# A change to a kernel

A Trainium2 kernel in raw Bass. Each change is traced through the code before it is run; then its result is given, and at the end why.

## The inputs

From the reference program:

~~~python
D_MODEL = 1024
BATCH = 1
SEQ = 256
DEPTH = 2
MOBA_HEADS = 8
MOBA_HEAD_DIM = 64
MOBA_WIDTH = MOBA_HEADS * MOBA_HEAD_DIM
MOBA_BLOCK = 256
MOBA_TOPK = 3
ROPE_THETA = 10000.0
RET_HEADS = 4
RET_QK_DIM = 128
RET_V_DIM = 256
RET_QK_WIDTH = RET_HEADS * RET_QK_DIM
RET_V_WIDTH = RET_HEADS * RET_V_DIM
RET_CHUNK = 256
PEER_N_KEYS = 128
PEER_N_EXPERTS = PEER_N_KEYS * PEER_N_KEYS
PEER_HEADS = 8
PEER_KEY_DIM = 256
PEER_TOPK = 16
PEER_TOKEN_CHUNK = 128
DN_ALPHA = (2.0 * DEPTH) ** 0.25
DN_BETA = (8.0 * DEPTH) ** -0.25
LN_EPS = 1e-5
NEG = -1e30
IN_SIZES = (MOBA_WIDTH, MOBA_WIDTH, MOBA_WIDTH, RET_QK_WIDTH, RET_QK_WIDTH, RET_V_WIDTH, RET_V_WIDTH, D_MODEL, D_MODEL)
IN_WIDTH = sum(IN_SIZES)
SPLIT_POINTS = tuple(int(v) for v in np.cumsum(IN_SIZES)[:-1])
kernel_name = 'hybrid_moba_retnet_peer_deepnorm'
_drawn_inputs = setup_inputs
def setup_inputs(seed: int = 0) -> dict:
    key = jax.random.key(seed)
    ks = jax.random.split(key, 14)
    f32 = jnp.float32
    offsets = np.concatenate([[0], np.cumsum(IN_SIZES)])
    col_scale = np.ones((IN_WIDTH,), np.float32)
    col_scale[offsets[2]:offsets[3]] = DN_BETA
    col_scale[offsets[5]:offsets[6]] = DN_BETA
    x = jax.random.normal(ks[0], (BATCH, SEQ, D_MODEL), f32)
    w_in = jax.random.normal(ks[1], (DEPTH, D_MODEL, IN_WIDTH), f32) * (D_MODEL ** -0.5) * jnp.asarray(col_scale)
    w_moba_out = jax.random.normal(ks[2], (DEPTH, MOBA_WIDTH, D_MODEL), f32) * (MOBA_WIDTH ** -0.5) * DN_BETA
    w_ret_out = jax.random.normal(ks[3], (DEPTH, RET_V_WIDTH, D_MODEL), f32) * (RET_V_WIDTH ** -0.5) * DN_BETA
    w_out = jax.random.normal(ks[4], (DEPTH, D_MODEL, D_MODEL), f32) * (D_MODEL ** -0.5) * DN_BETA
    ln1_g = 1.0 + 0.02 * jax.random.normal(ks[5], (DEPTH, D_MODEL), f32)
    ln1_b = 0.02 * jax.random.normal(ks[6], (DEPTH, D_MODEL), f32)
    peer_w_query = jax.random.normal(ks[7], (DEPTH, D_MODEL, PEER_HEADS * PEER_KEY_DIM), f32) * (D_MODEL ** -0.5)
    peer_sub_keys = jax.random.normal(ks[8], (DEPTH, 2, PEER_N_KEYS, PEER_KEY_DIM // 2), f32) * ((PEER_KEY_DIM // 2) ** -0.5)
    peer_u = jax.random.normal(ks[9], (DEPTH, PEER_N_EXPERTS, D_MODEL), f32) * (D_MODEL ** -0.5)
    peer_v = jax.random.normal(ks[10], (DEPTH, PEER_N_EXPERTS, D_MODEL), f32) * DN_BETA
    ln2_g = 1.0 + 0.02 * jax.random.normal(ks[11], (DEPTH, D_MODEL), f32)
    ln2_b = 0.02 * jax.random.normal(ks[12], (DEPTH, D_MODEL), f32)
    return {'x': x, 'w_in': w_in, 'w_moba_out': w_moba_out, 'w_ret_out': w_ret_out, 'w_out': w_out,
            'ln1_g': ln1_g, 'ln1_b': ln1_b, 'peer_w_query': peer_w_query, 'peer_sub_keys': peer_sub_keys,
            'peer_u': peer_u, 'peer_v': peer_v, 'ln2_g': ln2_g, 'ln2_b': ln2_b}
def setup_inputs(seed=0):
    import zlib
    import numpy as np
    out = dict(_drawn_inputs(seed))
    spreads = {}
    factors = {}
    for name, (base, spread) in spreads.items():
        noise = np.random.default_rng([zlib.crc32(name.encode()), seed]).standard_normal(out[name].shape)
        drawn = base * np.exp(spread * noise) if base else spread * noise
        out[name] = __import__('jax').numpy.asarray(drawn.astype(out[name].dtype))
    for name, factor in factors.items():
        out[name] = (out[name] * factor).astype(out[name].dtype)
    return out
~~~

## The kernel

This version passes the check below. Parts that the changes do not touch are left out, as marked.

~~~python
from contextlib import ExitStack
import concourse.bass as bass
from concourse import mybir
F32 = mybir.dt.float32
I32 = mybir.dt.int32
U32 = mybir.dt.uint32
ALU = mybir.AluOpType
ACT = mybir.ActivationFunctionType
AX_X = mybir.AxisListType.X
P = 128
D = 1024
KD = D // P
SEQ = 256
NT = SEQ // P
DEPTH = 2
IN_WIDTH = 6656
BLK = 512
MH, MD = 8, 64
RH, RK, RV = 4, 128, 256
PH, PK, NKEY, NSEL = 8, 128, 128, 16
NEXP = NKEY * NKEY
ALPHA = (2.0 * DEPTH) ** 0.25
EPS = 1e-5
SCALE = MD ** -0.5
GELU_C = 0.7978845608028654
GELU_A = 0.044715
LOWEST = -3.0e38
HEADS = NT * PH
UNITS = ([("in", n) for n in range(IN_WIDTH // BLK)]
         + [("moba", 0), ("ret", 0), ("moba", 1), ("ret", 1), ("out", 0), ("out", 1), ("keys", 0)]
         + [("query", n) for n in range(4)])
W_RING = 3
UNIT = KD * BLK
assert len(UNITS) % W_RING == 0
U_RING = 8
DIAGS = 4
IDX_BUFS = 3
assert (HEADS - 1) % IDX_BUFS == 0
D_FILLS = ([(b, t) for b in ("q_a", "k_a", "q_r") for t in range(NT)]
           + [("s0", g) for g in range(2)] + [("s1", g) for g in range(4)]
           + [("k_r", t) for t in range(NT)]
           + [("sc0", g) for g in range(2)] + [("sc1", g) for g in range(2)]
           + [(b, t) for b in ("g_r0", "g_r1") for t in range(NT)]
           + [("ya", t) for t in range(NT)]
           + [("yr", t, g) for t in range(NT) for g in range(2)]
           + [("br", hf, w, g) for hf in range(2) for g in range(2) for w in range(2)]
           + [("mix", hf, t) for hf in range(2) for t in range(NT)])
A_FILLS = ([("xT", t, g) for t in range(NT) for g in range(2)]
           + [("v_a", t) for t in range(NT)]
           + [(b, t) for b in ("qaT", "kaT") for t in range(NT)]
# ... lines 51 to 57 left out
ND, NA = len(D_FILLS), len(A_FILLS)
assert ND % 4 == 0 and NA % 4 == 0
CONSTS = {}
# ... lines 61 to 65 left out
N_CONST = _at
def build(nc, x, w_in, w_moba_out, w_ret_out, w_out, ln1_g, ln1_b, peer_w_query, peer_sub_keys,
          peer_u, peer_v, ln2_g, ln2_b, consts, out):
    ctx = ExitStack()
    with ctx:
        def sb(name, cols, dt=F32):
            return ctx.enter_context(nc.sbuf_tensor(name, [P, cols], dt))
        def sem(name):
            return ctx.enter_context(nc.semaphore(name))
        const_sb = sb("const_sb", N_CONST)
# ... lines 76 to 84 left out
        t512 = sb("t512", BLK)
        small = sb("small", 512)
        def const(name):
            o, w = CONSTS[name]
            return const_sb[:, o:o + w]
        ident, alpha_i, mask = const("ident"), const("alpha_i"), const("mask")
# ... lines 91 to 96 left out
        def cut(whole, sizes):
            at, parts = 0, []
            for s in sizes:
                parts.append(whole[:, at:at + s])
                at += s
            assert at <= whole.shape[-1]
            return parts
        va, vr, gr, gT, p0, p1, pT0, pT1 = cut(
            arena, (NT * 512, NT * D, NT * D, 2 * KD * SEQ, MH * P, MH * SEQ, MH * SEQ, MH * P))
# ... lines 106 to 108 left out
        gT = gT.rearrange("p (k s) -> p k s", s=SEQ)
# ... lines 110 to 114 left out
        xs = x_sb[:, :].rearrange("p (t n) -> p t n", t=NT)
        xT = xT_sb[:, :].rearrange("p (k s) -> p k s", k=KD)
        mergedT = merged_sb[:, :].rearrange("p (k s) -> p k s", k=KD)
# ... lines 118 to 120 left out
        yaT = ya_sb[:, :].rearrange("p (c s) -> p c s", s=SEQ)
        yrT = yr_sb[:, :].rearrange("p (c s) -> p c s", s=SEQ)
# ... lines 123 to 126 left out
        qT_ring, key_T, diags, cur, cur2 = cut(merged_sb, (2 * SEQ, 2 * NKEY, DIAGS * P, 2 * NKEY, 2 * NKEY))
        qT_ring = qT_ring.rearrange("p (r s) -> p r s", r=2)
        key_T = key_T.rearrange("p (q k) -> p q k", q=2)
# ... lines 130 to 138 left out
        stats = stats.rearrange("p (n c) -> p n c", c=6)
        mv = mv.rearrange("p (n c) -> p n c", c=2)
# ... lines 141 to 148 left out
        banks = ctx.enter_context(nc.psum_tensor("banks", [P, 8, BLK], F32))
        acc = banks[:, 4:6, :]
        x_ps = banks[:, 6:8, :].rearrange("p a n -> p (a n)")
        def d_bank(*name):
            return banks[:, D_FILLS.index(name) % 4, :]
        def a_bank(*name):
            return banks[:, 4 + A_FILLS.index(name) % 4, :]
        const_in = sem("const_in")
        lnp_in = sem("lnp_in")
        w_in_sem = [sem(f"w_arrived{s}") for s in range(W_RING)]
        w_used = sem("w_used")
        d_full, d_used = sem("d_full"), sem("d_used")
        a_full, a_used = sem("a_full"), sem("a_used")
# ... lines 162 to 166 left out
        q_full, q_used = sem("q_full"), sem("q_used")
        s_full, s_used = sem("s_full"), sem("s_used")
# ... lines 169 to 184 left out
        v_flat = peer_v.rearrange("l e d -> (l e) d")
        def unit(kind, n):
            k = UNITS.index((kind, n))
            tile = w_ring[:, (k % W_RING) * UNIT:(k % W_RING + 1) * UNIT]
            if kind == "moba":
                return tile[:, 0:4 * BLK].rearrange("p (k n) -> p k n", k=4)
            if kind == "keys":
                return tile[:, 0:2 * PK].rearrange("p (q d) -> p q d", q=2)
            return tile.rearrange("p (k n) -> p k n", k=KD)
        def rot_slot(src, t):
            return {"q_a": 0, "k_a": 2, "q_r": 0, "k_r": 2}[src] + t
        def head_of(t, g, c):
            return g + 2 * c if t == 0 else 4 * (g // 2) + g % 2 + 2 * c
        block = ctx.enter_context(nc.Block())
        @block.sync
        def _(sp):
            sp.dma_start(xs, x[0].rearrange("(t p) n -> p t n", p=P)).then_inc(const_in, 16)
            sp.dma_start(const_sb[:, :], consts).then_inc(const_in, 16)
            with sp.Fori(0, DEPTH) as l:
                for k, (kind, n) in enumerate(UNITS):
                    cols = slice(n * BLK, (n + 1) * BLK)
                    if kind == "keys":
                        src = peer_sub_keys[l].rearrange("q k d -> k q d")
                    else:
                        w = {"in": w_in, "moba": w_moba_out, "ret": w_ret_out, "out": w_out,
                             "query": peer_w_query}[kind]
                        src = w[l, :, cols].rearrange("(k p) n -> p k n", p=P)
                    sp.wait_ge(w_used, l * len(UNITS) + k + 1)
                    sp.dma_start(unit(kind, n), src).then_inc(w_in_sem[k % W_RING], 16)
            for t in range(NT):
                sp.wait_ge(ln2_done, NT * (DEPTH - 1) + t + 2)
                sp.dma_start(out[0, t * P:(t + 1) * P, :], xs[:, t, :]).then_inc(out_done, 16)
            sp.wait_ge(out_done, 16 * NT)
        @block.gpsimd
        def _(pool):
            def u_gather(i, b, j):
                pool.wait_ge(u_used, i * NSEL + j + 1)
                pool.sem_inc(order, 1)
                pool.indirect_dma_start(u_rows[:, j % U_RING, :], None, u_flat,
                                        bass.IndirectOffsetOnAxis(ap=idx[b][:, j:j + 1], axis=0)
                                        ).then_inc(u_in[j % U_RING], 16)
            def v_gather(i, b, j):
                pool.wait_ge(v_used, i * NSEL + j + 1)
                pool.sem_inc(order, 1)
                pool.indirect_dma_start(v_rows[:, j % U_RING, :], None, v_flat,
                                        bass.IndirectOffsetOnAxis(ap=idx[b][:, j:j + 1], axis=0)
                                        ).then_inc(v_in[j % U_RING], 16)
            def take(i, b):
                pool.wait_ge(sel_done, i + 1)
                pool.sem_inc(order, 1)
                pool.tensor_copy(idx[b], idx_next).then_inc(idx_moved, 1)
                pool.wait_ge(idx_moved, i + 1)
                pool.sem_inc(idx_taken, 1)
            with pool.Fori(0, DEPTH) as l:
                take(l * HEADS, 0)
                for j in range(NSEL):
                    u_gather(l * HEADS, 0, j)
                with pool.Fori(1, HEADS, IDX_BUFS) as h:
                    for step in range(IDX_BUFS):
                        b = (1 + step) % IDX_BUFS
                        i = l * HEADS + h + step
                        take(i, b)
                        for j in range(NSEL):
                            u_gather(i, b, j)
                            v_gather(i - 1, (b - 1) % IDX_BUFS, j)
                for j in range(NSEL):
                    v_gather(l * HEADS + HEADS - 1, (HEADS - 1) % IDX_BUFS, j)
        @block.tensor
        def _(pe):
# ... lines 254 to 256 left out
            with pe.Fori(0, DEPTH) as l:
                def unit_in(kind, n):
                    k = UNITS.index((kind, n))
                    pe.wait_ge(w_in_sem[k % W_RING], l * (16 * len(UNITS) // W_RING) + 16 * (k // W_RING + 1))
                    return unit(kind, n)
                def d_start(*name):
                    pe.wait_ge(d_used, l * ND + D_FILLS.index(name) + 1)
                    return d_bank(*name)
                def a_start(*name):
                    pe.wait_ge(a_used, l * NA + A_FILLS.index(name) + 1)
                    return a_bank(*name)
                def d_ready(*name):
                    pe.wait_ge(d_used, l * ND + D_FILLS.index(name) + 5)
                def a_ready(*name):
                    pe.wait_ge(a_used, l * NA + A_FILLS.index(name) + 5)
                def transposes(tiles, bank):
                    for c, tile in enumerate(tiles):
                        last = pe.transpose(bank[:, c * P:(c + 1) * P], tile, ident)
                    return last
# ... lines 276 to 283 left out
                def block_(kind, n, name):
                    w = unit_in("in", n)
                    start, full = (d_start, d_full) if kind == "d" else (a_start, a_full)
                    for t in range(NT):
                        bank = start(name, t)
                        for k in range(KD):
                            last = pe.matmul(bank, xT[:, k, t * P:(t + 1) * P], w[:, k, :],
                                             start=(k == 0), stop=(k == KD - 1))
                        last.then_inc(full, 1)
                    pe.wait_ge(full, fills(full, name))
                    pe.sem_inc(w_used, 1)
                def fills(full, name):
                    if full is d_full:
                        return l * ND + D_FILLS.index((name, NT - 1)) + 1
                    return l * NA + A_FILLS.index((name, NT - 1)) + 1
                def qk_transposes(src, dst):
                    for t in range(NT):
                        d_ready(src, t)
                        bank = a_start(dst, t)
                        r = rot_slot(src, t)
                        transposes([rot[:, r, c * P:(c + 1) * P] for c in range(4)], bank).then_inc(a_full, 1)
# ... lines 305 to 381 left out
                for b in range(4):
                    w = unit_in("in", 9 + b)
                    for g in range(2):
# ... lines 385 to 390 left out
                        last.then_inc(a_full, 1)
                    pe.wait_ge(a_full, l * NA + A_FILLS.index(("gate", b, 1)) + 1)
                    pe.sem_inc(w_used, 1)
                d_ready("yr", 1, 1)
# ... lines 395 to 398 left out
                                   bank).then_inc(a_full, 1)
                a_ready("yrT", 1, 1)
                for hf in range(2):
                    wm, wr = unit_in("moba", hf), unit_in("ret", hf)
                    for g in range(2):
                        for which, (w, y, kk) in enumerate(((wm, yaT, 4), (wr, yrT, KD))):
                            bank = d_start("br", hf, g, which)
                            for c in range(2):
                                col = (2 * g + c) * P
                                for k in range(kk):
                                    last = pe.matmul(bank[:, c * SEQ:(c + 1) * SEQ], w[:, k, col:col + P],
                                                     y[:, k, :], start=(k == 0), stop=(k == kk - 1))
                            last.then_inc(d_full, 1)
                    pe.wait_ge(d_full, l * ND + D_FILLS.index(("br", hf, 1, 1)) + 1)
                    pe.sem_inc(w_used, 2)
                d_ready("br", 1, 1, 1)
                for hf in range(2):
                    w = unit_in("out", hf)
                    for t in range(NT):
                        bank = d_start("mix", hf, t)
                        for k in range(KD):
                            last = pe.matmul(bank, mergedT[:, k, t * P:(t + 1) * P], w[:, k, :],
                                             start=(k == 0), stop=(k == KD - 1))
                        last.then_inc(d_full, 1)
                    pe.wait_ge(d_full, l * ND + D_FILLS.index(("mix", hf, 1)) + 1)
                    pe.sem_inc(w_used, 1)
                for t in range(NT):
                    pe.wait_ge(ln1_done, l * NT + t + 1)
                    for g in range(2):
                        bank = a_start("x1T", t, g)
                        transposes([xs[:, t, (4 * g + c) * P:(4 * g + c + 1) * P] for c in range(4)],
                                   bank).then_inc(a_full, 1)
                nq = 2 + 2 * PH
                keys = unit_in("keys", 0)
                for q in range(2):
                    pe.wait_ge(q_used, l * nq + q + 1)
                    pe.transpose(banks[:, q, 0:NKEY], keys[:, q, :], ident).then_inc(q_full, 1)
                pe.wait_ge(q_full, l * nq + 2)
                pe.sem_inc(w_used, 1)
                a_ready("x1T", 1, 1)
                def queries(hp):
                    w = unit_in("query", hp // 4)
                    pe.wait_ge(q_used, l * nq + 2 + hp + 1)
                    for k in range(KD):
                        last = pe.matmul(banks[:, hp % 2, 0:SEQ], w[:, k, (hp % 4) * P:(hp % 4 + 1) * P],
                                         xT[:, k, :], start=(k == 0), stop=(k == KD - 1))
                    last.then_inc(q_full, 1)
                    if hp % 4 == 3:
                        pe.wait_ge(q_full, l * nq + 2 + hp + 1)
                        pe.sem_inc(w_used, 1)
                def head_scores(hp):
                    pe.wait_ge(q_used, l * nq + 2 + hp + 3)
                    pe.wait_ge(s_used, l * (2 * PH + 2) + hp + 1)
                    for c in range(NT):
                        last = pe.matmul(banks[:, 2 + hp % 2, c * NKEY:(c + 1) * NKEY],
                                         qT_ring[:, hp % 2, c * P:(c + 1) * P], key_T[:, hp % 2, :],
                                         start=True, stop=True)
                    last.then_inc(s_full, 1)
                for hp in range(2 * PH):
                    queries(hp)
                    if hp >= 1:
                        head_scores(hp - 1)
                head_scores(2 * PH - 1)
                for c in range(NT):
                    pe.wait_ge(acc_free, l * NT + c + 1)
                    for hf in range(2):
                        pe.matmul(acc[:, hf, :], alpha_i, xs[:, c, hf * BLK:(hf + 1) * BLK], start=True, stop=False)
                    def sum_head(i, closes=False):
                        for j in range(NSEL):
                            pe.wait_ge(diag_done, i * NSEL + j + 2)
                            pe.wait_ge(v_in[j % U_RING], i * (16 * NSEL // U_RING) + 16 * (j // U_RING + 1))
                            for hf in range(2):
                                last = pe.matmul(acc[:, hf, :], diags[:, j % DIAGS, :],
                                                 v_rows[:, j % U_RING, hf * BLK:(hf + 1) * BLK],
                                                 start=False, stop=closes and j == NSEL - 1)
                            last.then_inc(v_used, 1)
# ... lines 475 to 478 left out
        def _(act):
# ... lines 480 to 482 left out
            act.sem_inc(fexp_done, 1)
            act.sem_inc(diag_done, 1)
            act.wait_ge(const_in, 32)
            with act.Fori(0, DEPTH) as l:
                def a_wait(*name):
                    act.wait_ge(a_full, l * NA + A_FILLS.index(name) + 1)
                    return a_bank(*name)
                def copy(dst, src, sem_):
                    act.activation(dst, src, ACT.Copy).then_inc(sem_, 1)
                def four(bank):
                    return bank.rearrange("p (c s) -> p c s", c=4)
                act.wait_ge(ln2_done, l * NT + 1)
                for n, prm in enumerate((ln1_g, ln1_b, ln2_g, ln2_b)):
                    act.dma_start(lnp[:, n, :], prm[l].partition_broadcast(P)).then_inc(lnp_in, 16)
                for t in range(NT):
                    for g in range(2):
                        copy(xT[:, 4 * g:4 * g + 4, t * P:(t + 1) * P], four(a_wait("xT", t, g)), a_used)
                for t in range(NT):
                    copy(va[:, t, :], a_wait("v_a", t), a_used)
                for dst, name in ((qaT, "qaT"), (kaT, "kaT")):
                    for t in range(NT):
                        copy(dst[:, :, t * P:(t + 1) * P], four(a_wait(name, t)), a_used)
                for t, p in ((0, p0), (1, p1)):
                    act.wait_ge(max_ready, l * NT + t + 1)
# ... lines 507 to 512 left out
                for dst, name in ((qrT, "qrT"), (krT, "krT")):
                    for t in range(NT):
                        copy(dst[:, :, t * P:(t + 1) * P], four(a_wait(name, t)), a_used)
                for g in range(2):
                    copy(pT0[:, 4 * g:4 * g + 4, 0:P], four(a_wait("pT0", g)), a_used)
                for g in range(4):
                    bank = four(a_wait("pT1", g))
                    act.activation(pT0[:, 2 * g:2 * g + 2, P:SEQ], bank[:, 0::2, :], ACT.Copy)
                    copy(pT1[:, 2 * g:2 * g + 2, :], bank[:, 1::2, :], a_used)
                for hf in range(2):
                    for t in range(NT):
                        act.wait_ge(d_full, l * ND + D_FILLS.index((f"g_r{hf}", t)) + 1)
                        act.activation(gr[:, t, hf * BLK:(hf + 1) * BLK], d_bank(f"g_r{hf}", t), ACT.Tanh,
                                       scale=0.5).then_inc(th_ready, 1)
                for t in range(NT):
                    for g in range(2):
                        copy(yaT[:, 2 * g:2 * g + 2, t * P:(t + 1) * P],
                             four(a_wait("yaT", t, g))[:, 0:2, :], a_used)
                for b in range(4):
                    for g in range(2):
                        bank = a_wait("gate", b, g)
                        act.activation(gT[:, 4 * b + 2 * g:4 * b + 2 * g + 2, :],
                                       bank.rearrange("p (c s) -> p c s", c=2), ACT.Tanh,
                                       scale=0.5).then_inc(a_used, 1)
                for name, dst in (("yrT", yrT), ("x1T", xT)):
                    for t in range(NT):
                        for g in range(2):
                            copy(dst[:, 4 * g:4 * g + 4, t * P:(t + 1) * P], four(a_wait(name, t, g)), a_used)
                nq = 2 + 2 * PH
                for q in range(2):
                    act.wait_ge(q_full, l * nq + q + 1)
                    copy(key_T[:, q, :], banks[:, q, 0:NKEY], q_used)
                by_head = scores.rearrange("p (c h k) -> p c h k", c=NT, k=NKEY)
                def query_out(hp):
                    act.wait_ge(q_full, l * nq + 2 + hp + 1)
                    if hp >= 2:
                        act.wait_ge(s_full, l * 2 * PH + hp - 1)
                    copy(qT_ring[:, hp % 2, :], banks[:, hp % 2, 0:SEQ], q_used)
                def scores_out(hp):
                    act.wait_ge(s_full, l * 2 * PH + hp + 1)
                    copy(by_head[:, :, hp, :],
                         banks[:, 2 + hp % 2, 0:NT * NKEY].rearrange("p (c k) -> p c k", c=NT), s_used)
                for hp in range(2 * PH):
                    query_out(hp)
                    if hp >= 1:
                        scores_out(hp - 1)
                scores_out(2 * PH - 1)
                act.drain().then_inc(s_used, 2)
                def final_exp(i):
                    act.wait_ge(sel_done, i + 1)
                    act.activation(gexp, fs, ACT.Exp, bias=negmax[:, 0:1], accum_out=gsum).then_inc(fexp_done, 1)
                def tanh_of(i):
                    act.wait_ge(pre_done, i + 1)
                    act.activation(hth, hx, ACT.Tanh, scale=GELU_C).then_inc(tanh_done, 1)
                def diagonals(i):
                    for j in range(NSEL):
                        act.wait_ge(v_used, i * NSEL + j + 1 + U_RING - DIAGS)
                        act.activation(diags[:, j % DIAGS, :], ident, ACT.Copy,
                                       scale=wts[:, j:j + 1]).then_inc(diag_done, 1)
                final_exp(l * HEADS)
                with act.Fori(0, HEADS - 1) as h:
                    i = l * HEADS + h
                    tanh_of(i)
# ... lines 576 to 583 left out
        def _(dve):
            def settle():
                dve.drain()
            def rsqrt(n, eps, gain):
                v, y, t = nv[:, 0:n], ny[:, 0:n], nt[:, 0:n]
                settle()
                dve.tensor_scalar(v, mv[:, 0:n, 1], eps, None, ALU.add)
                settle()
                dve.tensor_scalar(t.bitcast(I32), v.bitcast(I32), 1, None, ALU.logical_shift_right)
                settle()
                dve.tensor_scalar(y.bitcast(I32), t.bitcast(I32), -1.0, float(0x5F3759DF), ALU.mult, ALU.add)
                settle()
                for step in range(3):
                    dve.tensor_tensor(t, y, y, ALU.mult)
                    settle()
                    dve.tensor_tensor(t, t, v, ALU.mult)
                    settle()
                    g = gain if step == 2 else 1.0
                    dve.tensor_scalar(t, t, -0.5 * g, 1.5 * g, ALU.mult, ALU.add)
                    settle()
                    dve.tensor_tensor(y, y, t, ALU.mult)
                    settle()
# ... lines 606 to 608 left out
            dve.sem_inc(u_used, U_RING)
            dve.sem_inc(acc_free, 1)
            dve.sem_inc(idx_taken, 1)
            dve.wait_ge(const_in, 32)
            with dve.Fori(0, DEPTH) as l:
                def d_wait(*name):
                    dve.wait_ge(d_full, l * ND + D_FILLS.index(name) + 1)
                    return d_bank(*name)
                def rope(src, t, heads, view, cos, sin):
                    bank = d_wait(src, t)
                    o = rot[:, rot_slot(src, t), :]
                    n = BLK // heads
# ... lines 621 to 628 left out
                    settle()
                    dve.tensor_tensor(o, o, t512[:, :], ALU.add).then_inc(d_used, 1)
                    settle()
                def halves(a, half):
                    n = a.shape[-1] // 2
                    return a[:, :, half * n:(half + 1) * n]
                def pairs(a, half):
                    return a[:, :, half::2]
# ... lines 637 to 688 left out
                for t in range(NT):
                    for h in range(RH):
# ... lines 691 to 698 left out
                        if h % 2:
                            done.then_inc(d_used, 1)
                            settle()
                dve.wait_ge(a_used, l * NA + A_FILLS.index(("gate", 3, 1)) + 5)
                dve.wait_ge(a_full, l * NA + A_FILLS.index(("krT", 1)) + 1)
                for hf in range(2):
                    for g in range(2):
                        c = 4 * hf + 2 * g
                        o = mergedT[:, c:c + 2, :]
                        o2 = t512[:, :].rearrange("p (c s) -> p c s", c=2)
                        a = d_wait("br", hf, g, 0).rearrange("p (c s) -> p c s", c=2)
                        dve.scalar_tensor_tensor(o, gT[:, c:c + 2, :], 1.0, a, ALU.add, ALU.mult).then_inc(d_used, 1)
                        b = d_wait("br", hf, g, 1).rearrange("p (c s) -> p c s", c=2)
                        dve.scalar_tensor_tensor(o2, gT[:, KD + c:KD + c + 2, :], 1.0, b, ALU.add, ALU.mult)
                        settle()
                        dve.tensor_tensor(o, o, o2, ALU.add).then_inc(d_used, 1)
                        settle()
                for hf in range(2):
                    for t in range(NT):
                        o = xs[:, t, hf * BLK:(hf + 1) * BLK]
                        dve.scalar_tensor_tensor(o, o, 2.0 * ALPHA, d_wait("mix", hf, t), ALU.mult,
                                                 ALU.add).then_inc(d_used, 1)
                settle()
                for t in range(NT):
                    for hf in range(2):
                        dve.bn_stats(stats[:, 2 * t + hf, :], xs[:, t, hf * BLK:(hf + 1) * BLK])
                settle()
                for t in range(NT):
                    dve.bn_aggr(mv[:, t, :], stats[:, 2 * t:2 * t + 2, :])
                rsqrt(NT, 4.0 * EPS, 1.0)
                dve.wait_ge(lnp_in, 64 * l + 64)
                for t in range(NT):
                    o = xs[:, t, :]
                    dve.tensor_scalar(o, o, mv[:, t, 0:1], ny[:, t:t + 1], ALU.subtract, ALU.mult)
                    settle()
                    dve.tensor_tensor(o, o, lnp[:, 0, :], ALU.mult)
                    settle()
                    dve.tensor_tensor(o, o, lnp[:, 1, :], ALU.add).then_inc(ln1_done, 1)
                settle()
                def select(i, h, fresh=False):
                    if fresh:
                        dve.wait_ge(s_used, l * (2 * PH + 2) + 2 * h + 4)
                    dve.tensor_copy(cur.rearrange("p q k -> p (q k)"), scores[:, bass.ds(h * 2 * NKEY, 2 * NKEY)])
                    settle()
                    for q in range(2):
                        dve.max(top[:, q, 0:8], cur[:, q, :])
                    settle()
                    for q in range(2):
                        dve.max_index(tidx[:, q, 0:8], top[:, q, 0:8], cur[:, q, :])
                        dve.match_replace(cur2[:, q, :], top[:, q, 0:8], cur[:, q, :], LOWEST)
                    settle()
                    for q in range(2):
                        dve.max(top[:, q, 8:16], cur2[:, q, :])
                    settle()
                    for q in range(2):
                        dve.max_index(tidx[:, q, 8:16], top[:, q, 8:16], cur2[:, q, :])
                    pair = [P, NSEL, NSEL]
                    dve.tensor_tensor(cand.rearrange("p (a b) -> p a b", a=NSEL),
                                      top[:, 0, :].unsqueeze(2).to_broadcast(pair),
                                      top[:, 1, :].unsqueeze(1).to_broadcast(pair), ALU.add)
                    settle()
                    dve.wait_ge(fexp_done, i + 1)
                    dve.tensor_copy(tidxf, tidx)
                    dve.max(fs[:, 0:8], cand)
                    settle()
                    dve.max_index(pos[:, 0:8], fs[:, 0:8], cand)
                    dve.match_replace(cand2, fs[:, 0:8], cand, LOWEST)
                    settle()
                    dve.max(fs[:, 8:16], cand2)
                    dve.tensor_scalar(negmax[:, 0:1], fs[:, 0:1], -1.0, None, ALU.mult)
                    settle()
                    dve.max_index(pos[:, 8:16], fs[:, 8:16], cand2)
                    settle()
                    dve.tensor_scalar(pos2[:, 0, :], pos, 4, None, ALU.logical_shift_right)
                    dve.tensor_scalar(pos2[:, 1, :], pos, NSEL - 1, None, ALU.bitwise_and)
                    settle()
                    dve.tensor_copy(posf, pos2)
                    settle()
                    for q in range(2):
                        dve.tensor_tensor(onehot4[:, q, :, :], posf[:, q, :].unsqueeze(2).to_broadcast(pair),
                                          iota.unsqueeze(1).to_broadcast(pair), ALU.is_equal)
                    settle()
                    for q in range(2):
                        dve.tensor_tensor(onehot4[:, q, :, :], onehot4[:, q, :, :],
                                          tidxf[:, q, :].unsqueeze(1).to_broadcast(pair), ALU.mult)
                    settle()
                    dve.tensor_reduce(picked, onehot4, AX_X, ALU.add)
                    settle()
                    dve.tensor_scalar(picked[:, 0, :], picked[:, 0, :], float(NKEY), lbase, ALU.mult, ALU.add)
                    settle()
                    dve.wait_ge(idx_taken, i + 1)
                    dve.tensor_tensor(idx_next, picked[:, 0, :], picked[:, 1, :], ALU.add).then_inc(sel_done, 1)
                def dots(i):
                    for j in range(NSEL):
                        dve.wait_ge(u_in[j % U_RING], i * (16 * NSEL // U_RING) + 16 * (j // U_RING + 1))
                        row = u_rows[:, j % U_RING, :]
                        dve.tensor_tensor_reduce(out=row, in0=row, in1=x_ps, scale=1.0, scalar=0.0, op0=ALU.mult,
                                                 op1=ALU.add, accum_out=hd[:, j:j + 1]).then_inc(u_used, 1)
                    settle()
                def weights(i):
                    dve.tensor_tensor(hx, hd, hd, ALU.mult)
                    dve.wait_ge(fexp_done, i + 2)
                    dve.reciprocal(ginv, gsum)
                    settle()
                    dve.tensor_scalar(hx, hx, GELU_A, 1.0, ALU.mult, ALU.add)
                    dve.tensor_scalar(gh, gexp, ginv, 0.5, ALU.mult, ALU.mult)
                    settle()
                    dve.tensor_tensor(hx, hx, hd, ALU.mult).then_inc(pre_done, 1)
                    dve.tensor_tensor(gh, gh, hd, ALU.mult)
                    settle()
                    dve.wait_ge(tanh_done, i + 1)
                    dve.wait_ge(diag_done, i * NSEL + 1)
                    dve.scalar_tensor_tensor(wts, hth, 1.0, gh, ALU.add, ALU.mult).then_inc(wts_done, 1)
                def dot_operand(c):
                    dve.tensor_copy(x_ps, xs[:, c, :])
                    settle()
                def second_norm(c):
                    dve.wait_ge(v_used, (l * HEADS + (c + 1) * PH) * NSEL + U_RING)
                    for hf in range(2):
                        dve.bn_stats(stats[:, hf, :], acc[:, hf, :])
# ... lines 819 to 822 left out
                    dve.tensor_scalar(o, acc.rearrange("p a n -> p (a n)"), mv[:, 0, 0:1], ny[:, 0:1],
                                      ALU.subtract, ALU.mult).then_inc(acc_free, 1)
                    settle()
                    dve.tensor_tensor(o, o, lnp[:, 2, :], ALU.mult)
                    settle()
                    dve.tensor_tensor(o, o, lnp[:, 3, :], ALU.add).then_inc(ln2_done, 1)
                base = l * HEADS
                dve.wait_ge(a_used, l * NA + NA + 4)
                dot_operand(0)
                select(base, 0, fresh=True)
                with dve.Fori(0, PH) as h:
                    select(base + h + 1, h + 1, fresh=True)
                    dots(base + h)
                    weights(base + h)
                dot_operand(1)
# ... lines 838 to 854 left out
    def put(name, a):
        o, w = CONSTS[name]
        c[:, o:o + w] = np.asarray(a).reshape(P, w)
# ... lines 858 to 873 left out
def kernel(**inputs):
# ... lines 875 to 882 left out
    args = [nc.dram_tensor(n, a.shape, mybir.dt.from_np(a.dtype), kind="ExternalInput").ap()
            for n, a in arrays.items()]
    out = nc.dram_tensor("out", (1, SEQ, D), F32, kind="ExternalOutput").ap()
# ... lines 886 to 888 left out
~~~

## The check

Each version is built for the chip and then run in the instruction-level simulator with its race detector on. The run must end, and the outputs must be finite and agree with the reference within bounds. A version can fail by a data race, a semaphore race, a deadlock, NaN or inf, wrong values, a read of memory that it has not written, or a refusal by the build. The simulator fills memory that was never written with NaN and refuses most reads of bytes that still belong to an earlier tile.

## Change 1, to the kernel above

~~~diff
--- before.py
+++ after.py
@@ -34,6 +34,9 @@
 assert len(UNITS) % W_RING == 0
 U_RING = 8
 DIAGS = 4
+QUERY_STEPS = ([(hp, (0,)) for hp in range(4)] + [(hp, (1,)) for hp in range(4)]
+               + [(hp, (0, 1)) for hp in range(4, 2 * PH)])
+FIRST_EXP = 9
 IDX_BUFS = 3
 assert (HEADS - 1) % IDX_BUFS == 0
 D_FILLS = ([(b, t) for b in ("q_a", "k_a", "q_r") for t in range(NT)]
@@ -43,8 +46,8 @@
            + [(b, t) for b in ("g_r0", "g_r1") for t in range(NT)]
            + [("ya", t) for t in range(NT)]
            + [("yr", t, g) for t in range(NT) for g in range(2)]
-           + [("br", hf, w, g) for hf in range(2) for g in range(2) for w in range(2)]
-           + [("mix", hf, t) for hf in range(2) for t in range(NT)])
+           + [("br", hf, w, g) for hf in range(2) for w in range(2) for g in range(2)]
+           + [("mix", hf, t) for t in range(NT) for hf in range(2)])
 A_FILLS = ([("xT", t, g) for t in range(NT) for g in range(2)]
            + [("v_a", t) for t in range(NT)]
            + [(b, t) for b in ("qaT", "kaT") for t in range(NT)]
@@ -154,6 +157,7 @@
         def a_bank(*name):
             return banks[:, 4 + A_FILLS.index(name) % 4, :]
         const_in = sem("const_in")
+        tables_in = sem("tables_in")
         lnp_in = sem("lnp_in")
         w_in_sem = [sem(f"w_arrived{s}") for s in range(W_RING)]
         w_used = sem("w_used")
@@ -199,7 +203,7 @@
         @block.sync
         def _(sp):
             sp.dma_start(xs, x[0].rearrange("(t p) n -> p t n", p=P)).then_inc(const_in, 16)
-            sp.dma_start(const_sb[:, :], consts).then_inc(const_in, 16)
+            sp.dma_start(ident, consts[:, 0:P]).then_inc(const_in, 16)
             with sp.Fori(0, DEPTH) as l:
                 for k, (kind, n) in enumerate(UNITS):
                     cols = slice(n * BLK, (n + 1) * BLK)
@@ -399,66 +403,73 @@
                                    bank).then_inc(a_full, 1)
                 a_ready("yrT", 1, 1)
                 for hf in range(2):
-                    wm, wr = unit_in("moba", hf), unit_in("ret", hf)
-                    for g in range(2):
-                        for which, (w, y, kk) in enumerate(((wm, yaT, 4), (wr, yrT, KD))):
-                            bank = d_start("br", hf, g, which)
+                    for which, (kind, y, kk) in enumerate((("moba", yaT, 4), ("ret", yrT, KD))):
+                        w = unit_in(kind, hf)
+                        for g in range(2):
+                            bank = d_start("br", hf, which, g)
                             for c in range(2):
                                 col = (2 * g + c) * P
                                 for k in range(kk):
                                     last = pe.matmul(bank[:, c * SEQ:(c + 1) * SEQ], w[:, k, col:col + P],
                                                      y[:, k, :], start=(k == 0), stop=(k == kk - 1))
                             last.then_inc(d_full, 1)
-                    pe.wait_ge(d_full, l * ND + D_FILLS.index(("br", hf, 1, 1)) + 1)
-                    pe.sem_inc(w_used, 2)
+                        pe.wait_ge(d_full, l * ND + D_FILLS.index(("br", hf, which, 1)) + 1)
+                        pe.sem_inc(w_used, 1)
                 d_ready("br", 1, 1, 1)
-                for hf in range(2):
-                    w = unit_in("out", hf)
-                    for t in range(NT):
+                w_halves = [unit_in("out", hf) for hf in range(2)]
+                for t in range(NT):
+                    for hf in range(2):
                         bank = d_start("mix", hf, t)
                         for k in range(KD):
-                            last = pe.matmul(bank, mergedT[:, k, t * P:(t + 1) * P], w[:, k, :],
+                            last = pe.matmul(bank, mergedT[:, k, t * P:(t + 1) * P], w_halves[hf][:, k, :],
                                              start=(k == 0), stop=(k == KD - 1))
                         last.then_inc(d_full, 1)
-                    pe.wait_ge(d_full, l * ND + D_FILLS.index(("mix", hf, 1)) + 1)
-                    pe.sem_inc(w_used, 1)
-                for t in range(NT):
+                        if t == NT - 1:
+                            pe.wait_ge(d_full, l * ND + D_FILLS.index(("mix", hf, t)) + 1)
+                            pe.sem_inc(w_used, 1)
+                def x1_transposes(t):
                     pe.wait_ge(ln1_done, l * NT + t + 1)
                     for g in range(2):
                         bank = a_start("x1T", t, g)
                         transposes([xs[:, t, (4 * g + c) * P:(4 * g + c + 1) * P] for c in range(4)],
                                    bank).then_inc(a_full, 1)
-                nq = 2 + 2 * PH
+                    a_ready("x1T", t, 1)
+                nq, ns = 2 + len(QUERY_STEPS), len(QUERY_STEPS)
                 keys = unit_in("keys", 0)
                 for q in range(2):
                     pe.wait_ge(q_used, l * nq + q + 1)
                     pe.transpose(banks[:, q, 0:NKEY], keys[:, q, :], ident).then_inc(q_full, 1)
                 pe.wait_ge(q_full, l * nq + 2)
                 pe.sem_inc(w_used, 1)
-                a_ready("x1T", 1, 1)
-                def queries(hp):
+                def queries(n):
+                    hp, chunks = QUERY_STEPS[n]
+                    tok = slice(chunks[0] * P, (chunks[-1] + 1) * P)
                     w = unit_in("query", hp // 4)
-                    pe.wait_ge(q_used, l * nq + 2 + hp + 1)
+                    pe.wait_ge(q_used, l * nq + 2 + n + 1)
                     for k in range(KD):
-                        last = pe.matmul(banks[:, hp % 2, 0:SEQ], w[:, k, (hp % 4) * P:(hp % 4 + 1) * P],
-                                         xT[:, k, :], start=(k == 0), stop=(k == KD - 1))
+                        last = pe.matmul(banks[:, n % 2, tok], w[:, k, (hp % 4) * P:(hp % 4 + 1) * P],
+                                         xT[:, k, tok], start=(k == 0), stop=(k == KD - 1))
                     last.then_inc(q_full, 1)
-                    if hp % 4 == 3:
-                        pe.wait_ge(q_full, l * nq + 2 + hp + 1)
+                    if hp % 4 == 3 and chunks[-1] == NT - 1:
+                        pe.wait_ge(q_full, l * nq + 2 + n + 1)
                         pe.sem_inc(w_used, 1)
-                def head_scores(hp):
-                    pe.wait_ge(q_used, l * nq + 2 + hp + 3)
-                    pe.wait_ge(s_used, l * (2 * PH + 2) + hp + 1)
-                    for c in range(NT):
-                        last = pe.matmul(banks[:, 2 + hp % 2, c * NKEY:(c + 1) * NKEY],
-                                         qT_ring[:, hp % 2, c * P:(c + 1) * P], key_T[:, hp % 2, :],
+                def head_scores(n):
+                    hp, chunks = QUERY_STEPS[n]
+                    pe.wait_ge(q_used, l * nq + 2 + n + 3)
+                    pe.wait_ge(s_used, l * (ns + 2) + n + 1)
+                    for c in chunks:
+                        last = pe.matmul(banks[:, 2 + n % 2, c * NKEY:(c + 1) * NKEY],
+                                         qT_ring[:, n % 2, c * P:(c + 1) * P], key_T[:, hp % 2, :],
                                          start=True, stop=True)
                     last.then_inc(s_full, 1)
-                for hp in range(2 * PH):
-                    queries(hp)
-                    if hp >= 1:
-                        head_scores(hp - 1)
-                head_scores(2 * PH - 1)
+                x1_transposes(0)
+                for n, (hp, chunks) in enumerate(QUERY_STEPS):
+                    if n == 4:
+                        x1_transposes(1)
+                    queries(n)
+                    if n >= 1:
+                        head_scores(n - 1)
+                head_scores(ns - 1)
                 for c in range(NT):
                     pe.wait_ge(acc_free, l * NT + c + 1)
                     for hf in range(2):
@@ -483,6 +494,7 @@
             act.sem_inc(fexp_done, 1)
             act.sem_inc(diag_done, 1)
             act.wait_ge(const_in, 32)
+            act.dma_start(const_sb[:, P:], consts[:, P:]).then_inc(tables_in, 16)
             with act.Fori(0, DEPTH) as l:
                 def a_wait(*name):
                     act.wait_ge(a_full, l * NA + A_FILLS.index(name) + 1)
@@ -534,30 +546,29 @@
                         act.activation(gT[:, 4 * b + 2 * g:4 * b + 2 * g + 2, :],
                                        bank.rearrange("p (c s) -> p c s", c=2), ACT.Tanh,
                                        scale=0.5).then_inc(a_used, 1)
-                for name, dst in (("yrT", yrT), ("x1T", xT)):
-                    for t in range(NT):
-                        for g in range(2):
-                            copy(dst[:, 4 * g:4 * g + 4, t * P:(t + 1) * P], four(a_wait(name, t, g)), a_used)
-                nq = 2 + 2 * PH
+                def transposed(name, dst, t):
+                    for g in range(2):
+                        copy(dst[:, 4 * g:4 * g + 4, t * P:(t + 1) * P], four(a_wait(name, t, g)), a_used)
+                for t in range(NT):
+                    transposed("yrT", yrT, t)
+                nq, ns = 2 + len(QUERY_STEPS), len(QUERY_STEPS)
                 for q in range(2):
                     act.wait_ge(q_full, l * nq + q + 1)
                     copy(key_T[:, q, :], banks[:, q, 0:NKEY], q_used)
                 by_head = scores.rearrange("p (c h k) -> p c h k", c=NT, k=NKEY)
-                def query_out(hp):
-                    act.wait_ge(q_full, l * nq + 2 + hp + 1)
-                    if hp >= 2:
-                        act.wait_ge(s_full, l * 2 * PH + hp - 1)
-                    copy(qT_ring[:, hp % 2, :], banks[:, hp % 2, 0:SEQ], q_used)
-                def scores_out(hp):
-                    act.wait_ge(s_full, l * 2 * PH + hp + 1)
-                    copy(by_head[:, :, hp, :],
-                         banks[:, 2 + hp % 2, 0:NT * NKEY].rearrange("p (c k) -> p c k", c=NT), s_used)
-                for hp in range(2 * PH):
-                    query_out(hp)
-                    if hp >= 1:
-                        scores_out(hp - 1)
-                scores_out(2 * PH - 1)
-                act.drain().then_inc(s_used, 2)
+                def query_out(n):
+                    chunks = QUERY_STEPS[n][1]
+                    tok = slice(chunks[0] * P, (chunks[-1] + 1) * P)
+                    act.wait_ge(q_full, l * nq + 2 + n + 1)
+                    if n >= 2:
+                        act.wait_ge(s_full, l * ns + n - 1)
+                    copy(qT_ring[:, n % 2, tok], banks[:, n % 2, tok], q_used)
+                def scores_out(n):
+                    hp, chunks = QUERY_STEPS[n]
+                    cs = slice(chunks[0], chunks[-1] + 1)
+                    act.wait_ge(s_full, l * ns + n + 1)
+                    copy(by_head[:, cs, hp, :],
+                         banks[:, 2 + n % 2, 0:NT * NKEY].rearrange("p (c k) -> p c k", c=NT)[:, cs, :], s_used)
                 def final_exp(i):
                     act.wait_ge(sel_done, i + 1)
                     act.activation(gexp, fs, ACT.Exp, bias=negmax[:, 0:1], accum_out=gsum).then_inc(fexp_done, 1)
@@ -569,7 +580,17 @@
                         act.wait_ge(v_used, i * NSEL + j + 1 + U_RING - DIAGS)
                         act.activation(diags[:, j % DIAGS, :], ident, ACT.Copy,
                                        scale=wts[:, j:j + 1]).then_inc(diag_done, 1)
-                final_exp(l * HEADS)
+                transposed("x1T", xT, 0)
+                for n in range(ns):
+                    if n == 4:
+                        transposed("x1T", xT, 1)
+                    query_out(n)
+                    if n >= 1:
+                        scores_out(n - 1)
+                    if n == FIRST_EXP:
+                        final_exp(l * HEADS)
+                scores_out(ns - 1)
+                act.drain().then_inc(s_used, 2)
                 with act.Fori(0, HEADS - 1) as h:
                     i = l * HEADS + h
                     tanh_of(i)
@@ -609,6 +630,7 @@
             dve.sem_inc(u_used, U_RING)
             dve.sem_inc(acc_free, 1)
             dve.sem_inc(idx_taken, 1)
+            dve.wait_ge(tables_in, 16)
             dve.wait_ge(const_in, 32)
             with dve.Fori(0, DEPTH) as l:
                 def d_wait(*name):
@@ -702,42 +724,41 @@
                 dve.wait_ge(a_used, l * NA + A_FILLS.index(("gate", 3, 1)) + 5)
                 dve.wait_ge(a_full, l * NA + A_FILLS.index(("krT", 1)) + 1)
                 for hf in range(2):
-                    for g in range(2):
-                        c = 4 * hf + 2 * g
-                        o = mergedT[:, c:c + 2, :]
-                        o2 = t512[:, :].rearrange("p (c s) -> p c s", c=2)
-                        a = d_wait("br", hf, g, 0).rearrange("p (c s) -> p c s", c=2)
-                        dve.scalar_tensor_tensor(o, gT[:, c:c + 2, :], 1.0, a, ALU.add, ALU.mult).then_inc(d_used, 1)
-                        b = d_wait("br", hf, g, 1).rearrange("p (c s) -> p c s", c=2)
-                        dve.scalar_tensor_tensor(o2, gT[:, KD + c:KD + c + 2, :], 1.0, b, ALU.add, ALU.mult)
-                        settle()
-                        dve.tensor_tensor(o, o, o2, ALU.add).then_inc(d_used, 1)
-                        settle()
-                for hf in range(2):
-                    for t in range(NT):
+                    for which in range(2):
+                        for g in range(2):
+                            c = 4 * hf + 2 * g
+                            o = mergedT[:, c:c + 2, :]
+                            b = d_wait("br", hf, which, g).rearrange("p (c s) -> p c s", c=2)
+                            gate = gT[:, KD * which + c:KD * which + c + 2, :]
+                            if which == 0:
+                                dve.scalar_tensor_tensor(o, gate, 1.0, b, ALU.add, ALU.mult).then_inc(d_used, 1)
+                            else:
+                                o2 = t512[:, :].rearrange("p (c s) -> p c s", c=2)
+                                dve.scalar_tensor_tensor(o2, gate, 1.0, b, ALU.add, ALU.mult)
+                                settle()
+                                dve.tensor_tensor(o, o, o2, ALU.add).then_inc(d_used, 1)
+                                settle()
+                dve.wait_ge(lnp_in, 64 * l + 64)
+                for t in range(NT):
+                    for hf in range(2):
                         o = xs[:, t, hf * BLK:(hf + 1) * BLK]
                         dve.scalar_tensor_tensor(o, o, 2.0 * ALPHA, d_wait("mix", hf, t), ALU.mult,
                                                  ALU.add).then_inc(d_used, 1)
-                settle()
-                for t in range(NT):
-                    for hf in range(2):
-                        dve.bn_stats(stats[:, 2 * t + hf, :], xs[:, t, hf * BLK:(hf + 1) * BLK])
-                settle()
-                for t in range(NT):
-                    dve.bn_aggr(mv[:, t, :], stats[:, 2 * t:2 * t + 2, :])
-                rsqrt(NT, 4.0 * EPS, 1.0)
-                dve.wait_ge(lnp_in, 64 * l + 64)
-                for t in range(NT):
+                        settle()
+                        dve.bn_stats(stats[:, hf, :], o)
+                    settle()
+                    dve.bn_aggr(mv[:, 0, :], stats[:, 0:2, :])
+                    rsqrt(1, 4.0 * EPS, 1.0)
                     o = xs[:, t, :]
-                    dve.tensor_scalar(o, o, mv[:, t, 0:1], ny[:, t:t + 1], ALU.subtract, ALU.mult)
+                    dve.tensor_scalar(o, o, mv[:, 0, 0:1], ny[:, 0:1], ALU.subtract, ALU.mult)
                     settle()
                     dve.tensor_tensor(o, o, lnp[:, 0, :], ALU.mult)
                     settle()
                     dve.tensor_tensor(o, o, lnp[:, 1, :], ALU.add).then_inc(ln1_done, 1)
                 settle()
-                def select(i, h, fresh=False):
-                    if fresh:
-                        dve.wait_ge(s_used, l * (2 * PH + 2) + 2 * h + 4)
+                def select(i, h, fresh=None):
+                    if fresh is not None:
+                        dve.wait_ge(s_used, l * (len(QUERY_STEPS) + 2) + fresh)
                     dve.tensor_copy(cur.rearrange("p q k -> p (q k)"), scores[:, bass.ds(h * 2 * NKEY, 2 * NKEY)])
                     settle()
                     for q in range(2):
@@ -827,11 +848,14 @@
                     settle()
                     dve.tensor_tensor(o, o, lnp[:, 3, :], ALU.add).then_inc(ln2_done, 1)
                 base = l * HEADS
+                select(base, 0, fresh=4)
                 dve.wait_ge(a_used, l * NA + NA + 4)
                 dot_operand(0)
-                select(base, 0, fresh=True)
-                with dve.Fori(0, PH) as h:
-                    select(base + h + 1, h + 1, fresh=True)
+                select(base + 1, 1, fresh=6)
+                dots(base)
+                weights(base)
+                with dve.Fori(1, PH) as h:
+                    select(base + h + 1, h + 1, fresh=2 * h + 10)
                     dots(base + h)
                     weights(base + h)
                 dot_operand(1)
~~~

### Trace

1. Hunks in order.
- Constants: `QUERY_STEPS` has 4+4+12 = 20 entries; `FIRST_EXP = 9`.
- `D_FILLS`: "br" order is now hf, which, g; "mix" is t outer, hf inner.
- New semaphore `tables_in`.
- SP loads only `ident` from `consts[:, 0:P]`.
- PE: the br and mix loops are reordered; x1 transposes go into a function called after the key transposes and again at n == 4. Banks 0/1 take queries, 2/3 scores.
- ACT: DMA of `const_sb[:, P:]`; x1T copies are split; `final_exp` moves inside the query loop.
- DVE: waits `tables_in`; br/mix reordered; norm per t; `select` takes `fresh`; head 0 is peeled.

2. Constants. Does PE read `alpha_i` before it lands? DVE passes `dve.wait_ge(tables_in, 16)` before any `ln1_done`, and PE waits for both `ln1_done` values before the alpha matmul. Ordered. The placement of `ident` in CONSTS is partly left out (shape_constants), so it is not judged.

3. br fills. PE order is (hf, which, g) and D_FILLS lists `("br", hf, w, g)` with w outside g; DVE waits in the same order. Each fill is consumed with one `d_used`. Units moba0, ret0, moba1, ret1 are released one at a time, in UNITS order. `mergedT` is written at which 0 and read at which 1 by `tensor_tensor`, with a `settle()` between. Closed.

4. Mix weights. out0 and out1 are units 17 and 18, slots 2 and 0. Loading them needs w_used 18 and 19, against an initial 3 plus releases: 15 and 16 releases, up to units 14 and 15, both already given. Both fit in the ring. Released after mix(0,1) and mix(1,1). No deadlock.

5. Per-token norm. `stats[:, 0:2]`, `mv[:, 0]` and `ny[:, 0:1]` are reused for t=1. A settle separates t=0's last read of mv/ny from the next writes, and `lnp_in` is waited earlier. xs columns of t=0 and t=1 are disjoint. Closed.

6. Score counts. Passing code: step hp waits `s_used` at hp+1 over two banks, so the start value is 2. New: after m copies in layer l the value is 22l+2+m. fresh=4 means 2 copies (hp 0,1, chunk 0). fresh=6 means 4 copies (hp 2,3). h=1: 12, ten copies, steps 8 and 9 (hp 4,5), head 2. h=4: 18, sixteen copies, hp 10,11, head 5. h=7: 24 = 2+20 plus the drain's 2, head 8. Right.

7. Deadlock at `final_exp`? At n=9 ACT has done scores_out(8). `select(base, 0, fresh=4)` needs 2 copies, `fexp_done` base+1 and `idx_taken` base+1, all available. Then `select(base + 1, 1)` waits `fexp_done` base+2, which that exp supplies. `dots(base)` frees the u ring, so Pool can issue gathers 8 to 15. `weights(base)` waits for the tanh, which ACT reaches after its score loop; after ln1, PE's score loop needs nothing from DVE but `select(base, 0)`, through ACT's `final_exp`. Closed.

8. xT and qT_ring. x1_transposes(0) ends with `a_ready("x1T", t, 1)` before queries(0) reads chunk 0; the same holds at n=4 for chunk 1. ACT calls `transposed("x1T", xT, 1)` at n==4, before query_out(4). head_scores(3) comes after queries(4) on both sides. query_out(n>=2) waits `s_full` for step n-2, guarding qT_ring. Unit query 0 is released at n=7. Closed.

9. What stops the key transposes from overwriting mix banks? ND is a multiple of 4, so the last four fills are mix(0,t0) bank 0, mix(1,t0) bank 1, mix(0,t1) bank 2, mix(1,t1) bank 3. The old code waited on `ln1_done` for both t before the keys, and ln1_done follows every mix read. That wait is now inside `x1_transposes`, called after the keys. The lines in front of `pe.transpose(banks[:, q, 0:NKEY], ...)` are now:
- `d_start("mix", 1, 1)`: d_used >= l*ND + ND. The count starts at 4, so this covers ND-4 consumptions, the last being br(1,1,1).
- `wait_ge(d_full, ...mix...)`: PE's own increments only.
- `unit_in("keys", 0)`: the DMA released by `w_used` from PE; nothing from DVE.
- `wait_ge(q_used, l * nq + q + 1)`.

10. Could `q_used` carry DVE's reads? Query step 0 waits l*nq+3 to reuse bank 0, so the start value is 2; head_scores waits 2+n+3, the same base. Each layer has 22 fills and 22 ACT copies, exactly nq, leaving no room for a DVE increment per layer. In layer 1 the wait for 23 is met by layer 0's copies (2+22 = 24). So it does not cover this layer's mix reads.

11. Hence DVE's `scalar_tensor_tensor(o, o, 2.0 * ALPHA, d_wait("mix", 0, 0), ...)` on bank 0, and mix(1,0) on bank 1, have no order against PE's transposes into columns 0:128 of the same banks. PE being later by timing is not an ordering. The Trainium skill's PSUM page says that a TensorE write and a VectorE read in one bank and quadrant need a semaphore guard.

12. Banks 2 and 3. x1_transposes(0) waits `ln1_done` l*NT+1 only. PE then runs queries(0), queries(1), head_scores(0) into bank 2, queries(2), head_scores(1) into bank 3, all before x1_transposes(1) at n=4. `s_used` 22l+1 and 22l+2 are met by the starting 2. DVE reads mix(0,1) in bank 2 and mix(1,1) in bank 3 only after that first `ln1_done`. The waits through `q_used` and `a_used` come from ACT, whose inputs trace back to ln1_done of t=0. Nothing orders these either: a second instance of the same fault.

13. Merged buffer aliases. key_T, qT_ring and cur overlay `mergedT`. ACT writes after `q_full`, which follows PE's waited mix completions; DVE writes cur after waiting for all mix fills. Closed. `scores` aliasing is left out.

14. Weighing. Counts, rings and deadlock paths close. The fault is the moved `ln1_done` guard: PE rewrites banks 0/1 with key transposes, then 2/3 with scores, unordered with DVE's mix reads. It is met first in layer 0 at the key transposes. By timing DVE probably reads before the overwrite, so values may well be right, but a race detector should report the missing order. Forecast: a data race on PSUM banks.

Verdict before the run: it fails with a data race (chance of passing: 9 in 100).

### Result

The version failed with a data race.

~~~text
PsumBankConflict: PSUM bank conflict (core 0): PE WRITE(banks) and the earlier DVE READ(banks) both use PSUM bank 0, partitions 0-31, and nothing orders them: the earlier instruction is DVE instruction #112 and engine PE is only synchronized with DVE instructions through #111.
Prior Instruction I-3826 : DVE TensorScalarPtr wait:S[d_full]>=R[DVE_tmp_3823] out=[dt.float32@x_sb_set:[[2048, 128], [1, 512]]] in=[dt.float32@x_sb_set:[[2048, 128], [1, 512]], 2.8284271247461903, dt.float32@banks_set:[[4096, 128], [1, 512]]] op0=AluOpType.mult reverse0=False op1=AluOpType.add reverse1=False apply_transpose=False is_tensor_scalar_addr=False is_scalar_tensor_tensor=True is_tensor_tensor_scan=False negate_second_output=False  update:S[d_used]++1
Current Instruction I-2071 :  PE Matmult wait:S[q_used]>=R[PE_tmp_2068] out=[dt.float32@banks_set:[[4096, 128], [1, 128]]] in=[dt.float32@const_sb_set:[[2320, 128], [1, 128]], dt.float32@w_ring_set+4096:[[12288, 128], [1, 128]]] start_tensor_calc=True stop_tensor_calc=True is_transpose=True tile_size=(128, 128) tile_position=(0, 0)  update:S[q_full]++1
~~~

## Trying a fix

Steps 9 to 11 found it: DVE #112, I-3826, is the mix(0,0) read of bank 0, and I-2071 is the q = 0 key transpose, waiting only on `q_used`. Step 12's second instance, scores over banks 2 and 3, needs the same `d_used` guard.

~~~diff
--- before.py
+++ after.py
@@ -438,4 +438,5 @@
                 keys = unit_in("keys", 0)
                 for q in range(2):
+                    d_ready("mix", q, 0)
                     pe.wait_ge(q_used, l * nq + q + 1)
                     pe.transpose(banks[:, q, 0:NKEY], keys[:, q, :], ident).then_inc(q_full, 1)
@@ -457,4 +458,6 @@
                     hp, chunks = QUERY_STEPS[n]
                     pe.wait_ge(q_used, l * nq + 2 + n + 3)
+                    if n < NT:
+                        d_ready("mix", n, 1)
                     pe.wait_ge(s_used, l * (ns + 2) + n + 1)
                     for c in chunks:
~~~

The four waits ask `d_used` for l*ND + ND + 1 to + 4, the values after each mix read of banks 0 to 3. DVE reaches them needing only mix fills that PE has finished, `lnp_in` and its own work, so no cycle forms. The residual risk is an aliasing fault in left-out buffers, such as `scores` or `u_rows`, or a misplaced `ident`, hidden by the first stop. Chance of passing: 85 in 100.

The patched version passed the check.

The pass confirms that the four `d_used` waits close the reported conflict and make no deadlock in the simulator; the patched version was not run on a chip. The patch cures the fault. Each wait covers one bank's mix read and stands ahead of PE's next write to that bank. The guard on banks 2 and 3 rests on the code, as no run tested it alone. The starting four of `d_used` is inferred from its waits.

## Why change 1 failed

The rule is in the message and on the Trainium skill's PSUM page: a TensorE write and a VectorE read of one bank and quadrant must be ordered. Before the change, PE's `x1T` loop waited for both `ln1_done` values, which follow every mix read. If the two overlap on a chip, `PSUM_COLLISION` and wrong reads follow, and a late DVE can lose mix data; the overlap itself was not run.

The trace in hindsight. Steps 9 to 11 decided it. Recounted: ND-4 consumptions end at `br(1,1,1)`; nq = 22; layer 1's first key wait is 23, against 24 already reached.

The fault of step 12 in banks 2 and 3 was not reached by the failing run, but the code bears it out. The patched version lacks it because `head_scores` waits on `d_ready("mix", n, 1)` for steps 0 and 1.

The patched version keeps the score counts, ring order and early `final_exp` of steps 4, 6 and 7, so in the simulator those doubts are settled. Step 2 left the place of `ident` open, and step 13 the aliasing of `scores`; the check passed with both as they are. The starting credits were inferred from waits.

To carry over. When a wait is moved later or split per token, list every PSUM bank whose reads by another engine it covered, and check that each PE write now in front of it is still ordered after those reads, by its own wait or by a wait that comes before it; a start wait on a four-bank ring leaves the last four reads uncovered.
